# A change to a kernel

A Trainium2 kernel in Tile. Each change is traced through the code before it is run; then its result is given, and at the end why.

## The inputs

From the reference program:

~~~python
D_MODEL = 1024
BATCH = 1
SEQ = 512
DEPTH = 1
DEC_BATCH = 8
DEC_SEQ = 8
PAST_LEN = 2048
PAGE_SIZE = 128
BRANCH_W = D_MODEL // 2
N_BRANCH = 3
RET_HEADS = 4
RET_DV = BRANCH_W // RET_HEADS
RET_DK = RET_DV // 2
RET_W = RET_HEADS * RET_DV
RET_CHUNK = 128
ATT_HEADS = 8
ATT_KV_HEADS = 2
ATT_DH = BRANCH_W // ATT_HEADS
WINDOW = 128
CONV_DIM = BRANCH_W
CONV_W = 3
D_FF = 4 * D_MODEL
D_PLE = 256
EPS = 1e-6
IN_SPLITS = (RET_HEADS * RET_DK, RET_HEADS * RET_DK, RET_W, RET_W,
             ATT_HEADS * ATT_DH, ATT_KV_HEADS * ATT_DH, ATT_KV_HEADS * ATT_DH,
             CONV_DIM, CONV_DIM, CONV_DIM, N_BRANCH * D_MODEL)
N_IN = sum(IN_SPLITS)
kernel_name = 'hybrid_retention_swa_shortconv_decoder_step'
_drawn_inputs = setup_inputs
def setup_inputs(seed: int = 0) -> dict:
    key = jax.random.key(seed)
    ks = jax.random.split(key, 24)
    f32 = jnp.float32
    win = min(WINDOW, PAST_LEN)
    def nrm(k, shape, scale):
        return jax.random.normal(k, shape, f32) * scale
    def gain(k):
        return 1.0 + 0.05 * jax.random.normal(k, (DEPTH, D_MODEL), f32)
    return {
        'x_prompt': nrm(ks[0], (BATCH, SEQ, D_MODEL), 1.0),
        'x_sample': nrm(ks[1], (DEC_BATCH, DEC_SEQ, D_MODEL), 1.0),
        'p_prompt': nrm(ks[2], (DEPTH, BATCH, SEQ, D_PLE), 1.0),
        'p_sample': nrm(ks[3], (DEPTH, DEC_BATCH, DEC_SEQ, D_PLE), 1.0),
        'state_ret': nrm(ks[4], (DEPTH, DEC_BATCH, RET_HEADS, RET_DK, RET_DV), 1.0),
        'cache_win_k': nrm(ks[5], (DEPTH, DEC_BATCH, win, ATT_KV_HEADS, ATT_DH), 1.0),
        'cache_win_v': nrm(ks[6], (DEPTH, DEC_BATCH, win, ATT_KV_HEADS, ATT_DH), 1.0),
        'state_conv': nrm(ks[7], (DEPTH, DEC_BATCH, CONV_W - 1, CONV_DIM), 1.0),
        'g_mix_pre': gain(ks[8]),
        'w_in': nrm(ks[9], (DEPTH, D_MODEL, N_IN), D_MODEL ** -0.5),
        'conv_w': nrm(ks[10], (DEPTH, CONV_W, CONV_DIM), CONV_W ** -0.5),
        'attn_sinks': nrm(ks[11], (DEPTH, ATT_HEADS), 0.5),
        'w_branch': nrm(ks[12], (DEPTH, N_BRANCH, BRANCH_W, D_MODEL), BRANCH_W ** -0.5),
        'w_out': nrm(ks[13], (DEPTH, D_MODEL, D_MODEL), D_MODEL ** -0.5),
        'g_mix_post': gain(ks[14]),
        'g_ffn_pre': gain(ks[15]),
        'w_ff1': nrm(ks[16], (DEPTH, D_MODEL, D_FF), D_MODEL ** -0.5),
        'w_ff2': nrm(ks[17], (DEPTH, D_FF, D_MODEL), D_FF ** -0.5),
        'g_ffn_post': gain(ks[18]),
        'g_ple': gain(ks[19]),
        'w_ple_gate': nrm(ks[20], (DEPTH, D_MODEL, D_MODEL), D_MODEL ** -0.5),
        'w_ple_proj': nrm(ks[21], (DEPTH, D_PLE, D_MODEL), D_PLE ** -0.5),
    }
def setup_inputs(seed=0):
    import zlib
    import numpy as np
    out = dict(_drawn_inputs(seed))
    spreads = {}
    factors = {'attn_sinks': 4.232, 'g_ple': 23.482}
    for name, (base, spread) in spreads.items():
        noise = np.random.default_rng([zlib.crc32(name.encode()), seed]).standard_normal(out[name].shape)
        drawn = base * np.exp(spread * noise) if base else spread * noise
        out[name] = __import__('jax').numpy.asarray(drawn.astype(out[name].dtype))
    for name, factor in factors.items():
        out[name] = (out[name] * factor).astype(out[name].dtype)
    return out
~~~

## The kernel

This version passes the check below.

~~~python
from contextlib import ExitStack
import concourse.bass as bass
import concourse.tile as tile
from concourse import bass_utils, mybir
from concourse._compat import with_exitstack
F32 = mybir.dt.float32
F32R = mybir.dt.float32r
AF = mybir.ActivationFunctionType
ALU = mybir.AluOpType
AX = mybir.AxisListType
P = 128
T = 576
H = 288
NP = 512
EPS = 1e-6
SLOPES = [2.0 ** (-(h + 1)) for h in range(8)]
C_IDENT, C_DMASK, C_QDEC, C_KDEC, C_CDEC, C_DMS, C_QDS, C_KDS, C_DIST, C_ATTS, C_END = (
    0, 128, 640, 1152, 1156, 1158, 1414, 1446, 1478, 1734, 2118)
S_G, S_CW, S_SC, S_SINK, S_SINKS, S_END = 0, 40, 52, 116, 124, 125
def panels():
    out = []
    def cols(name, ms):
        for m in ms:
            out.append([(name, k, m) for k in range(8)])
    cols("rq", range(2))
    cols("rk", range(2))
    cols("rv", range(4))
    cols("rg", range(4))
    for t in range(4):
        cols("cc", [t])
        cols("ch", [t])
        cols("cb", [t])
    for n in ("conv", "ret", "att"):
        if n == "ret":
            cols("ak", [0])
            cols("av", [0])
            cols("aq", range(4))
        for mp in range(4):
            cols("g" + n, [2 * mp])
            out.append([("b" + n, k, m) for m in (2 * mp, 2 * mp + 1) for k in range(4)])
            cols("g" + n, [2 * mp + 1])
    cols("wo", range(8))
    out.append([("pp", k, m) for m in range(4) for k in range(2)])
    for c in range(4):
        cols("f1", range(8 * c, 8 * c + 8))
        out.extend([[("f2", 8 * c + k, m) for k in range(8)] for m in range(8)])
    out.append([("pp", k, m) for m in range(4, 8) for k in range(2)])
    cols("pg", range(8))
    return out
@with_exitstack
def decoder_step(ctx: ExitStack, tc: tile.TileContext, xT, pT, W, consts, smalls, s0q, s0t, ckT, cv,
                 yT, o_rp, o_rs, o_akT, o_avT, o_ck, o_cv, o_conv):
    nc = tc.nc
    V, A, G, PE = nc.vector, nc.scalar, nc.gpsimd, nc.tensor
    cpool = ctx.enter_context(tc.tile_pool(name="cpool", bufs=1))
    big = ctx.enter_context(tc.tile_pool(name="big", bufs=14))
    wst = ctx.enter_context(tc.tile_pool(name="wst", bufs=2))
    whi = ctx.enter_context(tc.tile_pool(name="whi", bufs=3))
    wlo = ctx.enter_context(tc.tile_pool(name="wlo", bufs=3))
    tmp = ctx.enter_context(tc.tile_pool(name="tmp", bufs=5))
    hlf = ctx.enter_context(tc.tile_pool(name="hlf", bufs=3))
    bgt = ctx.enter_context(tc.tile_pool(name="bgt", bufs=5))
    sml = ctx.enter_context(tc.tile_pool(name="sml", bufs=4))
    psum = ctx.enter_context(tc.tile_pool(name="psum", bufs=8, space=bass.MemoryType.PSUM))
    uid = [0]
    def nm(s):
        uid[0] += 1
        return f"{s}{uid[0]}"
    def bigt(dt=F32, s="big"):
        return big.tile([P, 4, T], dt, tag="big", name=nm(s))
    def tmpt(dt=F32):
        return tmp.tile([P, T], dt, tag="tmp", name=nm("tmp"))
    def bgtile(dt=F32):
        return bgt.tile([P, 512], dt, tag="bgt", name=nm("bgt"))
    def bank(s="ps"):
        return psum.tile([P, 512], F32, tag="ps", name=nm(s))
    def halft():
        return hlf.tile([P, H], F32, tag="hlf", name=nm("hlf"))
    class Act8:
        def __init__(self, dt=F32, s="a8", n=2):
            self.t = [bigt(dt, s) for _ in range(n)]
        def __call__(self, k):
            return self.t[k // 4][:, k % 4, :]
    plan = panels()
    wprep = {}
    def prep(j, pieces=1):
        if j >= len(plan) or j in wprep:
            return
        st = wst.tile([P, 8, P], F32, tag="wst", name=nm("wst"))
        hi = whi.tile([P, 8, P], F32R, tag="whi", name=nm("whi"))
        lo = wlo.tile([P, 8, P], F32R, tag="wlo", name=nm("wlo"))
        wprep[j] = (hi, lo)
        n = 8 // pieces
        for q in range(pieces):
            c = slice(n * q, n * q + n)
            nc.sync.dma_start(out=st[:, c, :].rearrange("p k m -> p (k m)"), in_=W[j][:, n * P * q:n * P * q + n * P])
            A.copy(out=hi[:, c, :], in_=st[:, c, :])
            V.tensor_tensor(out=lo[:, c, :], in0=st[:, c, :], in1=hi[:, c, :].bitcast(F32), op=ALU.subtract)
            yield
    pos = [0]
    def need(j):
        for _ in prep(j):
            pass
    def nextw(ahead=2):
        j = pos[0]
        for q in range(j, j + ahead + 1):
            need(q)
        pos[0] += 1
        return wprep.pop(j)
    bg = []
    def pump(n=1):
        for _ in range(n):
            while bg:
                try:
                    next(bg[0])
                    break
                except StopIteration:
                    bg.pop(0)
    def drain():
        while bg:
            pump()
    HS = (slice(0, H), slice(H, T))
    def mm(w, kw, ps, xh, xl, first, last):
        hi, lo = w
        for lhs, rhs, s, e in ((hi, xh, first, False), (hi, xl, False, False), (lo, xh, False, last)):
            for i, p in enumerate(ps):
                if p is not None:
                    PE.matmul(p[:, :H], lhsT=lhs[:, kw, :], rhs=rhs[:, HS[i]], start=s, stop=e)
    def unit(w, xh, xl, kws, ks, half=None):
        ps = [bank("pm") if half in (None, i) else None for i in range(2)]
        n = len(ks)
        for q in range(n):
            mm(w, kws[q], ps, xh(ks[q]), xl(ks[q]), q == 0, q == n - 1)
            if q % 4 == 3:
                pump()
        return ps
    def kgroup(ws, xh, xl, half=None):
        ps = [[bank("pm") if half in (None, i) else None for i in range(2)] for _ in ws]
        for k in range(8):
            for w, p in zip(ws, ps):
                mm(w, k, p, xh(k), xl(k), k == 0, k == 7)
        return ps
    sm = cpool.tile([P, S_END], F32, name="sm")
    A.dma_start(out=sm, in_=smalls)
    X = Act8(F32, "x")
    cst = cpool.tile([P, C_END], F32, name="cst")
    ident = cst[:, C_IDENT:C_IDENT + P]
    ones_d = cpool.tile([P, P], F32, name="ones_d")
    V.memset(ones_d, 1.0 / 1024.0)
    ones_h = cpool.tile([P, P], F32, name="ones_h")
    V.memset(ones_h, 1.0 / 128.0)
    mhalf = cpool.tile([P, 18], F32, name="mhalf")
    V.memset(mhalf, -0.5)
    def gain(i, k):
        return sm[:, S_G + 8 * i + k:S_G + 8 * i + k + 1]
    def rsqrt(v, w, out, c=1.0):
        nb = w // 32
        t1 = tmpt()
        V.transpose(t1[:, :w], v)
        tv = t1[:, :w].rearrange("p (b q) -> p b q", q=32)
        a = sml.tile([P, 18], F32, tag="rs_a", name=nm("rs_a"))
        b = sml.tile([P, 18], F32, tag="rs_b", name=nm("rs_b"))
        d = sml.tile([P, 18], F32, tag="rs_d", name=nm("rs_d"))
        a, b, d = a[:, :nb], b[:, :nb], d[:, :nb]
        V.tensor_scalar(a, tv[:, :, 0], EPS, None, op0=ALU.add)
        G.tensor_tensor(out=b, in0=a, in1=mhalf[:, :nb], op=ALU.pow)
        V.scalar_tensor_tensor(d, b, -0.5 * c, b, op0=ALU.mult, op1=ALU.mult)
        V.tensor_tensor(out=d, in0=d, in1=a, op=ALU.mult)
        t2 = tmpt()
        t2v = t2[:, :w].rearrange("p (b q) -> p b q", q=32)
        V.scalar_tensor_tensor(t2v, d.unsqueeze(2).to_broadcast([P, nb, 32]), 1.5 * c,
                               b.unsqueeze(2).to_broadcast([P, nb, 32]), op0=ALU.add, op1=ALU.mult)
        V.transpose(out, t2[:, :w])
    def stats(sq_sum, rb, i):
        p = bank("pb")
        PE.matmul(p[:, :H], lhsT=ones_d, rhs=sq_sum[:, HS[i]], start=True, stop=True)
        rsqrt(p[:, :H], H, rb[:, HS[i]])
    def sqsum(src, k, acc):
        if k == 0:
            A.activation(acc, src, AF.Square)
        else:
            s = tmpt()
            A.activation(s, src, AF.Square)
            V.tensor_tensor(out=acc, in0=acc, in1=s, op=ALU.add)
    def split_gain(src, gi, k, hi, lo):
        A.activation(hi, src, AF.Copy, scale=gain(gi, k))
        V.scalar_tensor_tensor(lo, src, gain(gi, k), hi.bitcast(F32), op0=ALU.mult, op1=ALU.subtract)
    def split(src, hi, lo):
        A.copy(out=hi, in_=src)
        V.tensor_tensor(out=lo, in0=src, in1=hi.bitcast(F32), op=ALU.subtract)
    def times_r(out, ps, r):
        for i in range(2):
            V.tensor_tensor(out=out[:, HS[i]], in0=ps[i][:, :H], in1=r[:, HS[i]], op=ALU.mult)
    XH, XL = Act8(F32R, "xh"), Act8(F32R, "xl")
    ss = cpool.tile([P, T], F32, tag="ss", name="ss1")
    rb = cpool.tile([P, T], F32, tag="rb", name="rb1")
    for k in range(8):
        A.dma_start(out=X(k), in_=xT[:, k, :])
    first = [prep(0, 4), prep(1, 4)]
    for k in range(8):
        if k % 2 == 0:
            for f in first:
                next(f)
        split_gain(X(k), 0, k, XH(k), XL(k))
    nc.sync.dma_start(out=cst, in_=consts)
    ps_first = kgroup([wprep.pop(0), wprep.pop(1)], XH, XL)
    pos[0] = 2
    for k in range(8):
        sqsum(X(k), k, ss)
    ident_k = list(range(8))
    ps_first.append(unit(nextw(), XH, XL, ident_k, ident_k))
    for i in range(2):
        stats(ss, rb, i)
    def z_unit():
        if ps_first:
            return ps_first.pop(0)
        return unit(nextw(), XH, XL, ident_k, ident_k)
    rq = bigt(F32, "rq")
    rk = bigt(F32, "rk")
    rv = bigt(F32, "rv")
    rg = bigt(F32, "rg")
    G.memset(rq, 0.0)
    for t in range(2):
        ps = z_unit()
        for hh in range(2):
            r = slice(64 * hh, 64 * hh + 64)
            for i in range(2):
                V.tensor_tensor(out=rq[r, 2 * t + hh, HS[i]], in0=ps[i][r, :H], in1=rb[r, HS[i]], op=ALU.mult)
    for t in range(2):
        times_r(rk[:, t, :], z_unit(), rb)
    for t in range(4):
        times_r(rv[:, t, :], z_unit(), rb)
    for t in range(4):
        z = tmpt()
        times_r(z, z_unit(), rb)
        th = tmpt()
        A.activation(th, z, AF.Tanh, scale=0.5)
        V.scalar_tensor_tensor(rg[:, t, :], th, 1.0, z, op0=ALU.add, op1=ALU.mult)
    RH, RL = bigt(F32R, "rh"), bigt(F32R, "rl")
    def ret_out(po, w, c0):
        ov = po[:, :4 * w]
        sq = bgtile()
        A.activation(sq[:, :4 * w], ov, AF.Square)
        yield
        pn = bank("pb")
        PE.matmul(pn[:, :4 * w], lhsT=ones_h, rhs=sq[:, :4 * w], start=True, stop=True)
        rs = bgtile()
        rsqrt(pn[:, :4 * w], 4 * w, rs[:, :4 * w], 0.5)
        t1 = bgtile()
        t1v = t1[:, :4 * w].rearrange("p (h i) -> p h i", h=4)
        V.tensor_tensor(out=t1v, in0=ov.rearrange("p (h i) -> p h i", h=4), in1=rg[:, :, c0:c0 + w], op=ALU.mult)
        V.tensor_tensor(out=t1[:, :4 * w], in0=t1[:, :4 * w], in1=rs[:, :4 * w], op=ALU.mult)
        split(t1v, RH[:, :, c0:c0 + w], RL[:, :, c0:c0 + w])
    def hrow(h):
        return slice(64 * (h % 2), 64 * (h % 2) + 64)
    def ret_gen():
        vt = big.tile([P, 4, T], F32, tag="big", name="vt")
        state = None
        for c in range(4):
            cs = slice(128 * c, 128 * c + 128)
            pv = bank("pb")
            for h in range(4):
                PE.transpose(pv[:, 128 * h:128 * h + 128], rv[:, h, cs], ident)
            vc = vt[:, c, :512]
            A.copy(out=vc, in_=pv)
            pst = bank("pb")
            for h in range(4):
                PE.matmul(pst[:, 128 * h:128 * h + 128], lhsT=rk[:, h // 2, cs], rhs=rq[:, h, cs],
                          start=True, stop=True)
            st = bgtile()
            V.tensor_tensor(out=st, in0=pst, in1=cst[:, C_DMASK:C_DMASK + 512], op=ALU.mult)
            pk = bank("pb")
            for hp in range(2):
                PE.transpose(pk[:, 128 * hp:128 * hp + 128], rk[:, hp, cs], ident)
            kd = bgtile()
            V.tensor_tensor(out=kd[:, :256].rearrange("p (h d) -> p h d", h=4),
                            in0=pk[:, :256].rearrange("p (h d) -> p h d", h=4),
                            in1=cst[:, C_KDEC:C_KDEC + 4].unsqueeze(2).to_broadcast([P, 4, 64]), op=ALU.mult)
            if c:
                qd = bgtile().rearrange("p (h i) -> p h i", h=4)
                V.tensor_tensor(out=qd, in0=rq[:, :, cs],
                                in1=cst[:, C_QDEC:C_QDEC + 512].rearrange("p (h i) -> p h i", h=4), op=ALU.mult)
            yield
            po = bank("pb")
            for h in range(4):
                o = po[:, 128 * h:128 * h + 128]
                PE.matmul(o, lhsT=vc[:, 128 * h:128 * h + 128], rhs=st[:, 128 * h:128 * h + 128], start=True, stop=c == 0)
                if c:
                    PE.matmul(o, lhsT=state[:, h // 2, :], rhs=qd[:, h, :], start=False, stop=True)
            yield
            pu = bank("pb")
            for h in range(4):
                PE.matmul(pu[hrow(h), 128 * (h // 2):128 * (h // 2) + 128], lhsT=kd[:, 64 * h:64 * h + 64],
                          rhs=vc[:, 128 * h:128 * h + 128], start=True, stop=True)
            new = sml.tile([P, 2, P], F32, tag="rstate", name=nm("rstate"), bufs=2)
            if c == 0:
                A.copy(out=new, in_=pu[:, :256].rearrange("p (h e) -> p h e", h=2))
            else:
                for hp in range(2):
                    V.scalar_tensor_tensor(new[:, hp, :], state[:, hp, :], cst[:, C_CDEC + hp:C_CDEC + hp + 1],
                                           pu[:, 128 * hp:128 * hp + 128], op0=ALU.mult, op1=ALU.add)
            state = new
            yield from ret_out(po, 128, 128 * c)
            yield
        G.dma_start(out=o_rp, in_=state)
        ts = slice(NP, T)
        pv = bank("pb")
        for h in range(4):
            PE.transpose(pv[:64, 128 * h:128 * h + 128], rv[:, h, ts], ident)
        vs = bgtile()
        A.copy(out=vs[:64, :], in_=pv[:64, :])
        pst = bank("pb")
        for h in range(4):
            PE.matmul(pst[:64, 64 * h:64 * h + 64], lhsT=rk[:, h // 2, ts], rhs=rq[:, h, ts],
                      start=True, stop=True)
        st = bgtile()
        V.tensor_tensor(out=st[:64, :256], in0=pst[:64, :256], in1=cst[:64, C_DMS:C_DMS + 256], op=ALU.mult)
        qbd = st[:, 256:].rearrange("p (h b g i) -> p h b g i", h=2, b=8, g=2)
        for h in range(4):
            V.tensor_tensor(out=qbd[:, h // 2, :, h % 2, :], in0=rq[:, h, ts].rearrange("p (b i) -> p b i", b=8),
                            in1=cst[:, C_QDS + 8 * h:C_QDS + 8 * h + 8].unsqueeze(1).to_broadcast([P, 8, 8]),
                            op=ALU.mult)
        yield
        pk = bank("pb")
        for hp in range(2):
            PE.transpose(pk[:64, 128 * hp:128 * hp + 128], rk[:, hp, ts], ident)
        ks = bgtile()
        A.copy(out=ks[:64, :256], in_=pk[:64, :256])
        po = bank("pb")
        for h in range(4):
            PE.matmul(po[:, 64 * h:64 * h + 64], lhsT=vs[:64, 128 * h:128 * h + 128], rhs=st[:64, 64 * h:64 * h + 64],
                      start=h == 0, stop=False, skip_group_check=True)
        yield
        pov = po[:, :256].rearrange("p (h b i) -> p h b i", h=4, b=8)
        for hp in range(2):
            for q in range(2):
                s0 = bgtile()
                nc.sync.dma_start(out=s0, in_=s0q[:, hp, 4 * q:4 * q + 4, :].rearrange("p b e -> p (b e)"))
                for b in range(4):
                    PE.matmul(pov[:, 2 * hp:2 * hp + 2, 4 * q + b, :], lhsT=s0[:, 128 * b:128 * b + 128],
                              rhs=qbd[:, hp, 4 * q + b, :, :], start=False, stop=True, skip_group_check=True)
                yield
        yield from ret_out(po, 64, NP)
        yield
        for h in range(4):
            kx = bgtile()
            V.tensor_tensor(out=kx[:64, :].rearrange("p (b d) -> p b d", b=8),
                            in0=ks[:64, 64 * h:64 * h + 64].unsqueeze(1).to_broadcast([64, 8, 64]),
                            in1=cst[:64, C_KDS + 8 * h:C_KDS + 8 * h + 8].unsqueeze(2).to_broadcast([64, 8, 64]),
                            op=ALU.mult)
            s0 = bgtile()
            nc.sync.dma_start(out=s0, in_=s0t[:, h, :])
            yield
            pu = bank("pb")
            PE.matmul(pu, lhsT=vs[:64, 128 * h:128 * h + 128], rhs=kx[:64, :], start=True, stop=True)
            cd = float((1.0 - 2.0 ** (-5.0 - h)) ** 8)
            V.scalar_tensor_tensor(s0, s0, cd, pu, op0=ALU.mult, op1=ALU.add)
            G.dma_start(out=o_rs[:, h, :], in_=s0)
    bg.append(ret_gen())
    CH, CL = bigt(F32R, "ch"), bigt(F32R, "cl")
    co = cpool.tile([P, 4, 18], F32, name="co")
    def conv_tile(t):
        def tap(j):
            return sm[:, S_CW + 3 * t + j:S_CW + 3 * t + j + 1]
        cc = tmpt()
        times_r(cc, z_unit(), rb)
        u = tmp.tile([P, 594], F32, tag="ubuf", name=nm("ubuf"), bufs=1)
        us = u[:, 514:].rearrange("p (b j) -> p b j", j=10)
        G.memset(u[:, 0:2], 0.0)
        G.tensor_copy(out=us[:, :, 0:2], in_=sm[:, S_SC + 16 * t:S_SC + 16 * t + 16].rearrange("p (b j) -> p b j", j=2))
        z = tmpt()
        times_r(z, z_unit(), rb)
        V.tensor_tensor(out=u[:, 2:514], in0=z[:, :NP], in1=cc[:, :NP], op=ALU.mult)
        V.tensor_tensor(out=us[:, :, 2:10], in0=z[:, NP:].rearrange("p (b j) -> p b j", j=8),
                        in1=cc[:, NP:].rearrange("p (b j) -> p b j", j=8), op=ALU.mult)
        y = tmpt()
        for yv, src in ((y[:, :NP], lambda j: u[:, j:j + NP]),
                        (y[:, NP:].rearrange("p (b j) -> p b j", j=8), lambda j: us[:, :, j:j + 8])):
            A.activation(yv, src(0), AF.Copy, scale=tap(0))
            V.scalar_tensor_tensor(yv, src(1), tap(1), yv, op0=ALU.mult, op1=ALU.add)
            V.scalar_tensor_tensor(yv, src(2), tap(2), yv, op0=ALU.mult, op1=ALU.add)
        G.tensor_copy(out=co[:, t, 0:2], in_=u[:, 512:514])
        G.tensor_copy(out=co[:, t, 2:18].rearrange("p (b j) -> p b j", j=2), in_=us[:, :, 8:10])
        cb = tmpt()
        times_r(cb, z_unit(), rb)
        V.tensor_tensor(out=y, in0=y, in1=cb, op=ALU.mult)
        split(y, CH[:, t, :], CL[:, t, :])
    for t in range(4):
        conv_tile(t)
    G.dma_start(out=o_conv, in_=co)
    def grow(g):
        return slice(64 * g, 64 * g + 64)
    def softmax(sv, nh, sink, rec):
        mx = sml.tile([P, 8], F32, tag="mx", name=nm("mx"))[:, :nh]
        nmx = sml.tile([P, 8], F32, tag="nmx", name=nm("nmx"))[:, :nh]
        den = sml.tile([P, 8], F32, tag="den", name=nm("den"))[:, :nh]
        es = sml.tile([P, 8], F32, tag="es", name=nm("es"))[:, :nh]
        V.tensor_reduce(out=mx, in_=sv, axis=AX.X, op=ALU.max)
        V.tensor_tensor(out=mx, in0=mx, in1=sink, op=ALU.max)
        V.tensor_scalar(nmx, mx, -1.0, None, op0=ALU.mult)
        for h in range(nh):
            A.activation(sv[:, h, :], sv[:, h, :], AF.Exp, bias=nmx[:, h:h + 1], accum_out=den[:, h:h + 1])
        V.tensor_tensor(out=es, in0=sink, in1=nmx, op=ALU.add)
        A.activation(es, es, AF.Exp)
        V.tensor_tensor(out=den, in0=den, in1=es, op=ALU.add)
        V.reciprocal(den, den)
        for h in range(nh):
            V.tensor_scalar(sv[:, h, :], sv[:, h, :], den[:, h:h + 1], None, op0=ALU.mult)
    def att_inputs():
        akv = bigt(F32, "akv")
        ak, av = akv[:, 0, :], akv[:, 1, :]
        avt = akv[:, 2:4, :].rearrange("p a b -> p (a b)")
        aq = bigt(F32, "aq")
        times_r(ak, z_unit(), rb)
        G.dma_start(out=o_akT, in_=ak[:, 384:])
        times_r(av, z_unit(), rb)
        G.dma_start(out=o_avT, in_=av[:, 384:])
        for t in range(4):
            ps = z_unit()
            for i in range(2):
                V.scalar_tensor_tensor(aq[:, t, HS[i]], ps[i][:, :H], 0.125, rb[:, HS[i]], op0=ALU.mult, op1=ALU.mult)
        return ak, av, avt, aq
    def att_gen(ak, av, avt, aq):
        AH, AL = ahl
        for q in range(2):
            pv = bank("pb")
            cs = range(4) if q == 0 else range(4, 5)
            for i, c in enumerate(cs):
                w = 128 if c < 4 else 64
                PE.transpose(pv[:w, 128 * i:128 * i + 128], av[:, 128 * c:128 * c + w], ident)
            if q == 0:
                A.copy(out=avt[:, :512], in_=pv)
            else:
                A.copy(out=avt[:64, 512:640], in_=pv[:64, :128])
        sink = sm[:, S_SINK:S_SINK + 8]
        def scores(n):
            w = 128 if n == 0 else 256
            k0 = max(0, 128 * (n - 1))
            s = bigt(F32, "s").rearrange("p a b -> p (a b)")[:, :8 * w].rearrange("p (h k) -> p h k", h=8)
            dist = cst[:, C_DIST + 256 - w:C_DIST + 256]
            for t in range(0, 4, 2):
                p = [bank("pb") for g in range(2)]
                for i in range(2):
                    for g in range(2):
                        PE.matmul(p[g][:, i * w:i * w + w], lhsT=aq[grow(g), t + i, 128 * n:128 * n + 128],
                                  rhs=ak[grow(g), k0:k0 + w], start=True, stop=True)
                for i in range(2):
                    for g in range(2):
                        h = 4 * g + t + i
                        V.scalar_tensor_tensor(s[:, h, :], dist, -SLOPES[h], p[g][:, i * w:i * w + w],
                                               op0=ALU.mult, op1=ALU.add)
                yield
            softmax(s, 8, sink, None)
            return s
        def values(n, s):
            nk = 1 if n == 0 else 2
            po = bank("pb")
            for kh in range(nk):
                chunk = n - nk + 1 + kh
                for g in range(2):
                    pt = bank("pb")
                    for t in range(4):
                        PE.transpose(pt[:, 128 * t:128 * t + 128], s[:, 4 * g + t, 128 * kh:128 * kh + 128], ident)
                    sb = bgtile()
                    A.copy(out=sb, in_=pt)
                    yield
                    PE.matmul(po[grow(g), :], lhsT=avt[:, 128 * chunk + 64 * g:128 * chunk + 64 * g + 64], rhs=sb,
                              start=kh == 0, stop=kh == nk - 1)
            pv = po.rearrange("p (t q) -> p t q", t=4)
            cs = slice(128 * n, 128 * n + 128)
            split(pv, AH[:, :, cs], AL[:, :, cs])
        ckv = [bigt(F32, "ckv").rearrange("p a b -> p (a b)")[:, :2048] for _ in range(1)][0]
        ck = ckv[:, :1024].rearrange("p (b s) -> p b s", b=8)
        cvv = ckv[:, 1024:].rearrange("p (b s) -> p b s", b=8)
        nc.sync.dma_start(out=ck, in_=ckT)
        nc.sync.dma_start(out=cvv, in_=cv)
        aqs = avt[:, 640:896]
        V.tensor_copy(out=aqs.rearrange("p (b t i) -> p t b i", b=8, t=4),
                      in_=aq[:, :, NP:].rearrange("p t (b i) -> p t b i", b=8))
        yield
        sq = [bgtile()[:, :384].rearrange("p (n k) -> p n k", n=2) for _ in range(2)]
        for q in range(2):
            p = bank("pb")
            for n in (2 * q, 2 * q + 1):
                c0 = 192 * (n % 2)
                for j in range(4):
                    b, g = 2 * n + j // 2, j % 2
                    lhs = aqs[grow(g), 32 * b:32 * b + 32]
                    PE.matmul(p[32 * j:32 * j + 32, c0:c0 + 128], lhsT=lhs, rhs=ck[grow(g), b, :], start=True, stop=True,
                              tile_position=(64 * g, 32 * j))
                for j in range(4):
                    b, g = 2 * n + j // 2, j % 2
                    lhs = aqs[grow(g), 32 * b:32 * b + 32]
                    PE.matmul(p[32 * j:32 * j + 32, c0 + 128:c0 + 192], lhsT=lhs, rhs=ak[grow(g), NP:], start=True,
                              stop=True, tile_position=(64 * g, 32 * j))
            pq = p[:, :384].rearrange("p (n k) -> p n k", n=2)
            V.tensor_tensor(out=sq[q][:, :, :128], in0=pq[:, :, :128],
                            in1=cst[:, C_ATTS:C_ATTS + 128].unsqueeze(1).to_broadcast([P, 2, 128]), op=ALU.add)
            V.tensor_tensor(out=sq[q][:, :, 128:], in0=pq[:, :, 128:],
                            in1=cst[:, C_ATTS + 128 + 128 * q:C_ATTS + 256 + 128 * q].rearrange("p (n k) -> p n k", n=2),
                            op=ALU.add)
            softmax(sq[q], 2, sm[:, S_SINKS:S_SINKS + 1].to_broadcast([P, 2]), None)
            yield
        yield
        pt = bank("pb")
        for n in range(4):
            PE.transpose(pt[:, 128 * n:128 * n + 128], sq[n // 2][:, n % 2, :128], ident)
        sc = bgtile()
        A.copy(out=sc, in_=pt)
        pt = bank("pb")
        for n in range(4):
            PE.transpose(pt[:64, 128 * n:128 * n + 128], sq[n // 2][:, n % 2, 128:], ident)
        sn = bgtile()
        A.copy(out=sn[:64, :], in_=pt[:64, :])
        yield
        po = bank("pb")
        snv = sn.rearrange("p (n b g c) -> p n b g c", n=4, b=2, g=2)
        for g in range(2):
            PE.matmul(po[grow(g), :256].rearrange("p (a c) -> p a c", a=8), lhsT=avt[:64, 512 + 64 * g:576 + 64 * g],
                      rhs=snv[:64, :, :, g, :].rearrange("p n b c -> p (n b) c"),
                      start=True, stop=False, skip_group_check=True)
        for b in range(8):
            for g in range(2):
                c0 = 128 * (b // 2) + 64 * (b % 2) + 32 * g
                PE.matmul(po[grow(g), 32 * b:32 * b + 32], lhsT=cvv[:, b, 64 * g:64 * g + 64], rhs=sc[:, c0:c0 + 32],
                          start=False, stop=True, skip_group_check=True)
        pv = po[:, :256].rearrange("p (b t i) -> p t b i", b=8, t=4)
        y = bgtile()
        yv = y[:, :256].rearrange("p (t b i) -> p t b i", t=4, b=8)
        A.copy(out=yv, in_=pv)
        y4 = y[:, :256].rearrange("p (t c) -> p t c", t=4)
        split(y4, AH[:, :, NP:], AL[:, :, NP:])
        G.dma_start(out=o_ck, in_=ck[:, :, 8:])
        G.dma_start(out=o_cv, in_=cvv[8:, :, :])
        prev = None
        for n in range(4):
            s = yield from scores(n)
            if prev is not None:
                yield from values(n - 1, prev)
            prev = s
        yield from values(3, prev)
    acc = Act8(F32, "acc")
    MH, ML = None, None
    bh_bl = {"conv": (CH, CL), "ret": (RH, RL)}
    for n, name in enumerate(("conv", "ret", "att")):
        if n == 1:
            att_in = att_inputs()
            drain()
            ahl = bh_bl["att"] = bigt(F32R, "ah"), bigt(F32R, "al")
            bg.append(att_gen(*att_in))
        if n == 2:
            drain()
            MH, ML = Act8(F32R, "mh"), Act8(F32R, "ml")
        bh, bl = bh_bl[name]
        wb = None
        for m in range(8):
            gps = unit(nextw(), XH, XL, ident_k, ident_k)
            z = tmpt()
            times_r(z, gps, rb)
            A.activation(z, z, AF.Tanh, scale=0.5)
            if m % 2 == 0:
                wb = nextw()
            bps = unit(wb, lambda k: bh[:, k, :], lambda k: bl[:, k, :], [4 * (m % 2) + k for k in range(4)], range(4))
            dst = acc(m) if n == 0 else tmpt()
            for i in range(2):
                V.scalar_tensor_tensor(dst[:, HS[i]], z[:, HS[i]], 1.0, bps[i][:, :H], op0=ALU.add, op1=ALU.mult)
            if n:
                V.tensor_tensor(out=acc(m), in0=acc(m), in1=dst, op=ALU.add)
            if n == 2:
                A.activation(MH(m), acc(m), AF.Copy, scale=0.5)
                V.scalar_tensor_tensor(ML(m), acc(m), 0.5, MH(m).bitcast(F32), op0=ALU.mult, op1=ALU.subtract)
    X1 = Act8(F32, "x1")
    for k in range(8):
        nc.sync.dma_start(out=X1(k), in_=xT[:, k, :])
    pps = []
    def pp_inputs():
        php = bigt(F32R, "php")
        PH, PL = php[:, 0:2, :], php[:, 2:4, :]
        for k in range(2):
            t = tmpt()
            nc.sync.dma_start(out=t, in_=pT[:, k, :])
            A.activation(PH[:, k, :], t, AF.Copy, scale=0.5)
            V.scalar_tensor_tensor(PL[:, k, :], t, 0.5, PH[:, k, :].bitcast(F32), op0=ALU.mult, op1=ALU.subtract)
        return PH, PL
    def pp_unit(w, m, pp, PH, PL):
        ps = unit(w, lambda k: PH[:, k, :], lambda k: PL[:, k, :], [2 * m, 2 * m + 1], range(2))
        for i in range(2):
            A.copy(out=pp[:, m, HS[i]], in_=ps[i][:, :H])
    def addsq(ssx, src, i, first):
        if first:
            A.activation(ssx[:, HS[i]], src, AF.Square)
        else:
            t = halft()
            A.activation(t, src, AF.Square)
            V.tensor_tensor(out=ssx[:, HS[i]], in0=ssx[:, HS[i]], in1=t, op=ALU.add)
    def handover(hin, lin, evac, src, gn, tag):
        php = pp_inputs()
        pp = bigt(F32, "pp")
        pps.append(pp)
        XH, XL = Act8(F32R, "xh" + tag), Act8(F32R, "xl" + tag)
        ra = cpool.tile([P, T], F32, tag="rb", name="ra" + tag)
        rn = cpool.tile([P, T], F32, tag="rn", name="rn" + tag)
        ssn = cpool.tile([P, T], F32, tag="ssn", name="ssn" + tag)
        def residual(i, ks):
            for k in ks:
                h, t = HS[i], halft()
                V.tensor_tensor(out=t, in0=src(k)[:, h], in1=ra[:, h], op=ALU.mult)
                V.tensor_tensor(out=X1(k)[:, h], in0=X1(k)[:, h], in1=t, op=ALU.add)
                split_gain(X1(k)[:, h], gn, k, XH(k)[:, h], XL(k)[:, h])
        def squares(i):
            for k in range(8):
                addsq(ssn, X1(k)[:, HS[i]], i, k == 0)
        w = []
        for q in range(3):
            w.append(nextw())
            evac(5 + q, unit(w[q], hin, lin, ident_k, ident_k, 0), 0)
        for q in range(3):
            ps = unit(w[q], hin, lin, ident_k, ident_k, 1)
            if q == 0:
                stats(evac.ss, ra, 0)
                residual(0, range(0, 3))
            evac(5 + q, ps, 1)
            residual(0, range(3 * q, min(3 * q + 3, 8)) if q else ())
        wp = nextw()
        for m in range(4):
            pp_unit(wp, m, pp, *php)
        stats(evac.ss, ra, 1)
        squares(0)
        w = [nextw(0)]
        pa, pb = [unit(w[0], XH, XL, ident_k, ident_k, 0)], []
        w.append(nextw(0))
        w.append(nextw(0))
        residual(1, range(8))
        pa.append(unit(w[1], XH, XL, ident_k, ident_k, 0))
        stats(ssn, rn, 0)
        pa.append(unit(w[2], XH, XL, ident_k, ident_k, 0))
        squares(1)
        for q in range(3):
            pb.append(unit(w[q], XH, XL, ident_k, ident_k, 1))
        need(pos[0])
        stats(ssn, rn, 1)
        return XH, XL, rn, [[a[0], b[1]] for a, b in zip(pa, pb)]
    mix = Act8(F32, "mix")
    def evac_mix(m, ps, half=None):
        for i in range(2):
            if half in (None, i):
                A.activation(mix(m)[:, HS[i]], ps[i][:, :H], AF.Copy, scale=gain(1, m))
                addsq(evac_mix.ss, ps[i][:, :H], i, m == 0)
    evac_mix.ss = cpool.tile([P, T], F32, tag="ss", name="ss2")
    for m in range(5):
        evac_mix(m, unit(nextw(), MH, ML, ident_k, ident_k))
    XH, XL, rb, ps_first = handover(MH, ML, evac_mix, mix, 2, "2")
    f = Act8(F32, "f")
    def evac_f(m, ps, half=None, c=3):
        for i in range(2):
            if half in (None, i):
                fm = f(m)[:, HS[i]]
                if c == 0:
                    A.copy(out=fm, in_=ps[i][:, :H])
                else:
                    V.tensor_tensor(out=fm, in0=fm, in1=ps[i][:, :H], op=ALU.add)
                if c == 3:
                    addsq(evac_f.ss, fm, i, m == 0)
                    A.activation(fm, fm, AF.Copy, scale=gain(3, m))
    evac_f.ss = cpool.tile([P, T], F32, tag="ss", name="ss4")
    for c in range(4):
        FH, FL = Act8(F32R, "fh"), Act8(F32R, "fl")
        for m in range(8):
            ps = z_unit()
            t = tmpt()
            for i in range(2):
                V.scalar_tensor_tensor(t[:, HS[i]], ps[i][:, :H], 0.0, rb[:, HS[i]], op0=ALU.max, op1=ALU.mult)
            A.activation(FH(m), t, AF.Square)
            V.tensor_tensor(out=t, in0=t, in1=t, op=ALU.mult)
            V.tensor_tensor(out=FL(m), in0=t, in1=FH(m).bitcast(F32), op=ALU.subtract)
        for m in range(8 if c < 3 else 5):
            evac_f(m, unit(nextw(), FH, FL, ident_k, ident_k), None, c)
    XH, XL, rb, ps_first = handover(FH, FL, evac_f, f, 4, "3")
    for m in range(8):
        if m == 7:
            w = nextw()
            ps = [unit(w, XH, XL, ident_k, ident_k, i)[i] for i in range(2)]
        else:
            ps = z_unit()
        z = tmpt()
        for i in range(2):
            zi = z[:, HS[i]]
            V.tensor_tensor(out=zi, in0=ps[i][:, :H], in1=rb[:, HS[i]], op=ALU.mult)
            A.activation(zi, zi, AF.Tanh, scale=0.5)
            V.scalar_tensor_tensor(zi, zi, 1.0, pps[m // 4][:, m % 4, HS[i]], op0=ALU.add, op1=ALU.mult)
            V.tensor_tensor(out=X1(m)[:, HS[i]], in0=X1(m)[:, HS[i]], in1=zi, op=ALU.add)
            nc.sync.dma_start(out=yT[:, m, HS[i]], in_=X1(m)[:, HS[i]])
def _constants():
    import numpy as np
    c = np.zeros((P, C_END), np.float64)
    lg = np.log1p(-np.exp2(-5.0 - np.arange(4)))
    i = np.arange(128)
    c[:, C_IDENT:C_IDENT + P] = np.eye(P)
    diff = i[None, :] - i[:, None]
    for h in range(4):
        c[:, C_DMASK + 128 * h:C_DMASK + 128 * h + 128] = np.where(diff >= 0, np.exp(lg[h] * np.maximum(diff, 0)), 0) / 8
        r = slice(64 * (h % 2), 64 * (h % 2) + 64)
        c[:, C_QDEC + 128 * h:C_QDEC + 128 * h + 128] = np.exp(lg[h] * (i + 1.0))
        c[:, C_KDEC + h] = np.exp(lg[h] * (127.0 - i)) / 8
        c[r, C_CDEC + h // 2] = np.exp(lg[h] * 128)
        j = np.arange(64)
        same = (j[:, None] // 8 == j[None, :] // 8) & (j[None, :] >= j[:, None])
        c[:64, C_DMS + 64 * h:C_DMS + 64 * h + 64] = np.where(
            same, np.exp(lg[h] * np.maximum(j[None, :] - j[:, None], 0)), 0) / 8
        c[:, C_QDS + 8 * h:C_QDS + 8 * h + 8] = np.exp(lg[h] * (np.arange(8) + 1.0))
        c[:64, C_KDS + 8 * h:C_KDS + 8 * h + 8] = np.where(
            j[:, None] // 8 == np.arange(8)[None, :], np.exp(lg[h] * (7.0 - j % 8))[:, None], 0) / 8
    dist = 128 + i[:, None] - np.arange(256)[None, :]
    c[:, C_DIST:C_DIST + 256] = np.where((dist >= 0) & (dist < 128), dist, 1e32)
    for p in range(P):
        j, t, q = p // 32, (p % 32) // 8, p % 8
        slope = SLOPES[4 * (j % 2) + t]
        for n in range(4):
            b = 2 * n + j // 2
            o = C_ATTS + 128 + 64 * n
            dc = 128 + q - i
            c[p, C_ATTS:C_ATTS + 128] = np.where(dc < 128, -slope * dc, -1e30)
            k = np.arange(64)
            dn = q - k % 8
            c[p, o:o + 64] = np.where((k // 8 == b) & (dn >= 0), -slope * dn, -1e30)
    return c.astype(np.float32)
_OUTS = [("yT", (P, 8, T)), ("o_rp", (P, 2, P)), ("o_rs", (P, 4, 512)), ("o_akT", (P, 192)), ("o_avT", (P, 192)),
         ("o_ck", (P, 8, 120)), ("o_cv", (120, 8, P)), ("o_conv", (P, 4, 18))]
def kernel(x_prompt, x_sample, p_prompt, p_sample, state_ret, cache_win_k, cache_win_v, state_conv,
           g_mix_pre, w_in, conv_w, attn_sinks, w_branch, w_out, g_mix_post,
           g_ffn_pre, w_ff1, w_ff2, g_ffn_post, g_ple, w_ple_gate, w_ple_proj):
    import numpy as np
    import concourse.bacc as _bacc
    from concourse.bass_utils import run_bass_kernel_spmd as _run
    a = np.asarray
    def feature_major(xp, xs):
        x = np.concatenate([a(xp).reshape(NP, -1), a(xs).reshape(T - NP, -1)], axis=0)
        return np.ascontiguousarray(x.T.reshape(-1, P, T).transpose(1, 0, 2))
    w = a(w_in)[0]
    heads = [64 * (4 * g + t) + d for t in range(4) for g in range(2) for d in range(64)]
    wb = a(w_branch)[0]
    mats = {
        "rq": w[:, 0:256], "rk": w[:, 256:512], "rv": w[:, 512:1024], "rg": w[:, 1024:1536],
        "aq": w[:, 1536:2048][:, heads], "ak": w[:, 2048:2176], "av": w[:, 2176:2304],
        "cb": w[:, 2304:2816], "cc": w[:, 2816:3328], "ch": w[:, 3328:3840],
        "gret": w[:, 3840:4864], "gatt": w[:, 4864:5888], "gconv": w[:, 5888:6912],
        "bret": wb[0], "batt": wb[1][heads], "bconv": wb[2],
        "wo": a(w_out)[0], "f1": a(w_ff1)[0], "f2": a(w_ff2)[0], "pg": a(w_ple_gate)[0], "pp": a(w_ple_proj)[0],
    }
    plan = panels()
    W = np.empty((len(plan), P, 8, P), np.float32)
    for j, tiles in enumerate(plan):
        for q, (name, k, m) in enumerate(tiles):
            W[j, :, q, :] = mats[name][128 * k:128 * k + 128, 128 * m:128 * m + 128]
    s0 = a(state_ret)[0]
    sinks = a(attn_sinks)[0]
    smalls = np.concatenate(
        [a(g)[0].reshape(8, P).T for g in (g_mix_pre, g_mix_post, g_ffn_pre, g_ffn_post, g_ple)]
        + [a(conv_w)[0].reshape(3, 4, P).transpose(2, 1, 0).reshape(P, 12),
           a(state_conv)[0].reshape(8, 2, 4, P).transpose(3, 2, 0, 1).reshape(P, 64),
           np.broadcast_to(sinks[None, :], (P, 8)),
           np.broadcast_to(sinks.reshape(1, 2, 4, 1), (2, 2, 4, 8)).reshape(P, 1)], axis=1)
    arrays = {
        "xT": feature_major(x_prompt, x_sample),
        "pT": feature_major(a(p_prompt)[0], a(p_sample)[0]),
        "W": W.reshape(len(plan), P, 8 * P),
        "consts": _constants(),
        "smalls": smalls,
        "s0q": s0.reshape(8, 2, 2, 64, P).transpose(2, 3, 1, 0, 4).reshape(P, 2, 8, P),
        "s0t": s0.transpose(3, 1, 0, 2).reshape(P, 4, 512),
        "ckT": a(cache_win_k)[0].reshape(8, P, P).transpose(2, 0, 1),
        "cv": a(cache_win_v)[0].reshape(8, P, P).transpose(1, 0, 2),
    }
    arrays = {n: np.ascontiguousarray(v) for n, v in arrays.items()}
    nc = _bacc.Bacc("TRN2", target_bir_lowering=False, num_devices=1)
    args = [nc.dram_tensor("in_" + n, v.shape, F32, kind="ExternalInput").ap() for n, v in arrays.items()]
    args += [nc.dram_tensor("out_" + n, s, F32, kind="ExternalOutput").ap() for n, s in _OUTS]
    with tile.TileContext(nc) as tc:
        decoder_step(tc, *args)
    r = _run(nc, [{"in_" + n: v for n, v in arrays.items()}], core_ids=[0])
    o = {n: a(r.results[0]["out_" + n]) for n, _ in _OUTS}
    y = o["yT"].transpose(2, 1, 0).reshape(T, 1024)
    win = []
    for new, old in ((o["o_akT"], o["o_ck"].transpose(1, 2, 0)), (o["o_avT"], o["o_cv"].transpose(1, 0, 2))):
        new = new.T
        win.append((new[:128].reshape(1, 1, 128, 2, 64),
                    np.concatenate([old, new[128:].reshape(8, 8, P)], axis=1).reshape(1, 8, 128, 2, 64)))
    conv = o["o_conv"]
    conv_p = conv[:, :, :2].transpose(2, 1, 0).reshape(1, 1, 2, 512)
    conv_s = conv[:, :, 2:].reshape(P, 4, 8, 2).transpose(2, 3, 1, 0).reshape(1, 8, 2, 512)
    ret_p = o["o_rp"].reshape(2, 64, 2, P).transpose(2, 0, 1, 3).reshape(1, 1, 4, 64, P)
    ret_s = o["o_rs"].reshape(P, 4, 8, 64).transpose(2, 1, 3, 0).reshape(1, 8, 4, 64, P)
    outs = (y[:NP].reshape(1, NP, 1024), y[NP:].reshape(8, 8, 1024), ret_p, win[0][0], win[1][0], conv_p,
            ret_s, win[0][1], win[1][1], conv_s)
    return tuple(np.ascontiguousarray(v) for v in outs)
~~~

## The check

Each version is built for the chip and then run in the instruction-level simulator with its race detector on. The run must end, and the outputs must be finite and agree with the reference within bounds. A version can fail by a data race, a semaphore race, a deadlock, NaN or inf, wrong values, a read of memory that it has not written, or a refusal by the build. The simulator fills memory that was never written with NaN and refuses most reads of bytes that still belong to an earlier tile. Tile gives a tile its slot at its first write; tiles of one tag take their slots in the order in which the code first writes them, while other ready work may be reordered; a deadlock over slots is found when the kernel is built.

## Change 1, to the kernel above

~~~diff
--- before.py
+++ after.py
@@ -194,13 +194,16 @@
     XH, XL = Act8(F32R, "xh"), Act8(F32R, "xl")
     ss = cpool.tile([P, T], F32, tag="ss", name="ss1")
     rb = cpool.tile([P, T], F32, tag="rb", name="rb1")
+    first = [prep(0, 2), prep(1, 2)]
     for k in range(8):
-        A.dma_start(out=X(k), in_=xT[:, k, :])
-    first = [prep(0, 4), prep(1, 4)]
-    for k in range(8):
-        if k % 2 == 0:
-            for f in first:
-                next(f)
+        if k in (0, 4):
+            next(first[0])
+        if k in (0, 1):
+            nc.sync.dma_start(out=X(k), in_=xT[:, k, :])
+        elif k % 2 == 0:
+            nc.sync.dma_start(out=X.t[k // 4][:, k % 4:k % 4 + 2, :], in_=xT[:, k:k + 2, :])
+        if k in (0, 4):
+            next(first[1])
         split_gain(X(k), 0, k, XH(k), XL(k))
     nc.sync.dma_start(out=cst, in_=consts)
     ps_first = kgroup([wprep.pop(0), wprep.pop(1)], XH, XL)
@@ -242,6 +245,7 @@
         sq = bgtile()
         A.activation(sq[:, :4 * w], ov, AF.Square)
         yield
+        yield
         pn = bank("pb")
         PE.matmul(pn[:, :4 * w], lhsT=ones_h, rhs=sq[:, :4 * w], start=True, stop=True)
         rs = bgtile()
@@ -281,12 +285,14 @@
                 V.tensor_tensor(out=qd, in0=rq[:, :, cs],
                                 in1=cst[:, C_QDEC:C_QDEC + 512].rearrange("p (h i) -> p h i", h=4), op=ALU.mult)
             yield
+            yield
             po = bank("pb")
             for h in range(4):
                 o = po[:, 128 * h:128 * h + 128]
                 PE.matmul(o, lhsT=vc[:, 128 * h:128 * h + 128], rhs=st[:, 128 * h:128 * h + 128], start=True, stop=c == 0)
                 if c:
                     PE.matmul(o, lhsT=state[:, h // 2, :], rhs=qd[:, h, :], start=False, stop=True)
+            yield
             yield
             pu = bank("pb")
             for h in range(4):
@@ -301,6 +307,7 @@
                                            pu[:, 128 * hp:128 * hp + 128], op0=ALU.mult, op1=ALU.add)
             state = new
             yield from ret_out(po, 128, 128 * c)
+            yield
             yield
         G.dma_start(out=o_rp, in_=state)
         ts = slice(NP, T)
@@ -321,6 +328,7 @@
                             in1=cst[:, C_QDS + 8 * h:C_QDS + 8 * h + 8].unsqueeze(1).to_broadcast([P, 8, 8]),
                             op=ALU.mult)
         yield
+        yield
         pk = bank("pb")
         for hp in range(2):
             PE.transpose(pk[:64, 128 * hp:128 * hp + 128], rk[:, hp, ts], ident)
@@ -331,6 +339,7 @@
             PE.matmul(po[:, 64 * h:64 * h + 64], lhsT=vs[:64, 128 * h:128 * h + 128], rhs=st[:64, 64 * h:64 * h + 64],
                       start=h == 0, stop=False, skip_group_check=True)
         yield
+        yield
         pov = po[:, :256].rearrange("p (h b i) -> p h b i", h=4, b=8)
         for hp in range(2):
             for q in range(2):
@@ -340,7 +349,9 @@
                     PE.matmul(pov[:, 2 * hp:2 * hp + 2, 4 * q + b, :], lhsT=s0[:, 128 * b:128 * b + 128],
                               rhs=qbd[:, hp, 4 * q + b, :, :], start=False, stop=True, skip_group_check=True)
                 yield
+                yield
         yield from ret_out(po, 64, NP)
+        yield
         yield
         for h in range(4):
             kx = bgtile()
@@ -350,6 +361,7 @@
                             op=ALU.mult)
             s0 = bgtile()
             nc.sync.dma_start(out=s0, in_=s0t[:, h, :])
+            yield
             yield
             pu = bank("pb")
             PE.matmul(pu, lhsT=vs[:64, 128 * h:128 * h + 128], rhs=kx[:64, :], start=True, stop=True)
@@ -593,7 +605,7 @@
             t = halft()
             A.activation(t, src, AF.Square)
             V.tensor_tensor(out=ssx[:, HS[i]], in0=ssx[:, HS[i]], in1=t, op=ALU.add)
-    def handover(hin, lin, evac, src, gn, tag):
+    def handover(hin, lin, evac, src, gn, tag, nxt):
         php = pp_inputs()
         pp = bigt(F32, "pp")
         pps.append(pp)
@@ -614,32 +626,49 @@
         for q in range(3):
             w.append(nextw())
             evac(5 + q, unit(w[q], hin, lin, ident_k, ident_k, 0), 0)
+        def later(f, *a):
+            yield
+            f(*a)
+            yield
+        bg.append(later(stats, evac.ss, ra, 0))
+        pump()
         for q in range(3):
             ps = unit(w[q], hin, lin, ident_k, ident_k, 1)
-            if q == 0:
-                stats(evac.ss, ra, 0)
-                residual(0, range(0, 3))
             evac(5 + q, ps, 1)
-            residual(0, range(3 * q, min(3 * q + 3, 8)) if q else ())
+            residual(0, ((), (0, 1), (2, 3))[q])
         wp = nextw()
-        for m in range(4):
-            pp_unit(wp, m, pp, *php)
+        pp_unit(wp, 0, pp, *php)
+        residual(0, (4, 5))
+        pp_unit(wp, 1, pp, *php)
+        residual(0, (6, 7))
+        pp_unit(wp, 2, pp, *php)
         stats(evac.ss, ra, 1)
         squares(0)
+        pp_unit(wp, 3, pp, *php)
         w = [nextw(0)]
         pa, pb = [unit(w[0], XH, XL, ident_k, ident_k, 0)], []
         w.append(nextw(0))
         w.append(nextw(0))
-        residual(1, range(8))
+        residual(1, range(4))
         pa.append(unit(w[1], XH, XL, ident_k, ident_k, 0))
         stats(ssn, rn, 0)
+        residual(1, range(4, 8))
         pa.append(unit(w[2], XH, XL, ident_k, ident_k, 0))
         squares(1)
         for q in range(3):
             pb.append(unit(w[q], XH, XL, ident_k, ident_k, 1))
-        need(pos[0])
-        stats(ssn, rn, 1)
-        return XH, XL, rn, [[a[0], b[1]] for a, b in zip(pa, pb)]
+        if nxt is evac_a:
+            fhl.extend((Act8(F32R, "fh"), Act8(F32R, "fl")))
+        for q in range(3):
+            nxt(q, pa[q], rn, 0)
+        bg.append(later(stats, ssn, rn, 1))
+        pump()
+        p3 = unit(nextw(), XH, XL, ident_k, ident_k)
+        for q in range(3):
+            nxt(q, pb[q], rn, 1)
+        for i in range(2):
+            nxt(3, p3, rn, i)
+        return XH, XL, rn
     mix = Act8(F32, "mix")
     def evac_mix(m, ps, half=None):
         for i in range(2):
@@ -649,7 +678,6 @@
     evac_mix.ss = cpool.tile([P, T], F32, tag="ss", name="ss2")
     for m in range(5):
         evac_mix(m, unit(nextw(), MH, ML, ident_k, ident_k))
-    XH, XL, rb, ps_first = handover(MH, ML, evac_mix, mix, 2, "2")
     f = Act8(F32, "f")
     def evac_f(m, ps, half=None, c=3):
         for i in range(2):
@@ -663,33 +691,41 @@
                     addsq(evac_f.ss, fm, i, m == 0)
                     A.activation(fm, fm, AF.Copy, scale=gain(3, m))
     evac_f.ss = cpool.tile([P, T], F32, tag="ss", name="ss4")
+    def evac_a(m, ps, r, half=None):
+        h = slice(0, T) if half is None else HS[half]
+        t = tmpt()
+        for i in range(2):
+            if half in (None, i):
+                V.scalar_tensor_tensor(t[:, HS[i]], ps[i][:, :H], 0.0, r[:, HS[i]], op0=ALU.max, op1=ALU.mult)
+        A.activation(fhl[0](m)[:, h], t[:, h], AF.Square)
+        V.tensor_tensor(out=t[:, h], in0=t[:, h], in1=t[:, h], op=ALU.mult)
+        V.tensor_tensor(out=fhl[1](m)[:, h], in0=t[:, h], in1=fhl[0](m)[:, h].bitcast(F32), op=ALU.subtract)
+    def evac_y(m, ps, r, i):
+        z = halft()
+        V.tensor_tensor(out=z, in0=ps[i][:, :H], in1=r[:, HS[i]], op=ALU.mult)
+        A.activation(z, z, AF.Tanh, scale=0.5)
+        V.scalar_tensor_tensor(z, z, 1.0, pps[m // 4][:, m % 4, HS[i]], op0=ALU.add, op1=ALU.mult)
+        V.tensor_tensor(out=X1(m)[:, HS[i]], in0=X1(m)[:, HS[i]], in1=z, op=ALU.add)
+        nc.sync.dma_start(out=yT[:, m, HS[i]], in_=X1(m)[:, HS[i]])
+    fhl = []
     for c in range(4):
-        FH, FL = Act8(F32R, "fh"), Act8(F32R, "fl")
-        for m in range(8):
-            ps = z_unit()
-            t = tmpt()
-            for i in range(2):
-                V.scalar_tensor_tensor(t[:, HS[i]], ps[i][:, :H], 0.0, rb[:, HS[i]], op0=ALU.max, op1=ALU.mult)
-            A.activation(FH(m), t, AF.Square)
-            V.tensor_tensor(out=t, in0=t, in1=t, op=ALU.mult)
-            V.tensor_tensor(out=FL(m), in0=t, in1=FH(m).bitcast(F32), op=ALU.subtract)
+        if c == 0:
+            XH, XL, rb = handover(MH, ML, evac_mix, mix, 2, "2", evac_a)
+        else:
+            fhl = [Act8(F32R, "fh"), Act8(F32R, "fl")]
+        for m in range(4 if c == 0 else 0, 8):
+            evac_a(m, unit(nextw(), XH, XL, ident_k, ident_k), rb)
         for m in range(8 if c < 3 else 5):
-            evac_f(m, unit(nextw(), FH, FL, ident_k, ident_k), None, c)
-    XH, XL, rb, ps_first = handover(FH, FL, evac_f, f, 4, "3")
-    for m in range(8):
+            evac_f(m, unit(nextw(), *fhl, ident_k, ident_k), None, c)
+    XH, XL, rb = handover(*fhl, evac_f, f, 4, "3", evac_y)
+    for m in range(4, 8):
         if m == 7:
             w = nextw()
             ps = [unit(w, XH, XL, ident_k, ident_k, i)[i] for i in range(2)]
         else:
-            ps = z_unit()
-        z = tmpt()
+            ps = unit(nextw(), XH, XL, ident_k, ident_k)
         for i in range(2):
-            zi = z[:, HS[i]]
-            V.tensor_tensor(out=zi, in0=ps[i][:, :H], in1=rb[:, HS[i]], op=ALU.mult)
-            A.activation(zi, zi, AF.Tanh, scale=0.5)
-            V.scalar_tensor_tensor(zi, zi, 1.0, pps[m // 4][:, m % 4, HS[i]], op0=ALU.add, op1=ALU.mult)
-            V.tensor_tensor(out=X1(m)[:, HS[i]], in0=X1(m)[:, HS[i]], in1=zi, op=ALU.add)
-            nc.sync.dma_start(out=yT[:, m, HS[i]], in_=X1(m)[:, HS[i]])
+            evac_y(m, ps, rb, i)
 def _constants():
     import numpy as np
     c = np.zeros((P, C_END), np.float64)
~~~

### Trace

**Step 1. The hunks in order.**
- Opening: `prep(0, 4)` becomes `prep(0, 2)`. X loads move to the sync queue, two alone and three in pairs. Touches wst/whi/wlo and X.
- `ret_out` and `ret_gen`: each yield inside them is doubled. Touches how long po, vt, bgt tiles and rq/rk/rv/rg live.
- `handover`: new parameter `nxt`; `later` queued through `bg`; residual, squares and pp_unit reordered; the first four output tiles evacuated inside. Touches tags big, ps, tmp, hlf, rb, rn, ssn.
- `evac_a`, `evac_y`, `fhl`: the inline bodies become functions; `f` and `evac_f.ss` are created before the first handover.
- Closing loops run m from 4, with `unit(nextw(), ...)` for `z_unit()`.

**Step 2. Opening loads.** Does every X(k) get written before `split_gain`? At k=0 and k=1 single loads run. At k=2 the target is `X.t[0][:, 2:4, :]` from `xT[:, 2:4, :]`; at k=4 it is X.t[1] 0:2; at k=6 it is X.t[1] 2:4. The odd k=3, 5, 7 read the second half of an earlier pair. All eight are covered.
Each generator is stepped at k=0 and k=4. With pieces=2, n=4, the column ranges are 0:512 and 512:1024, so both panels are complete before `kgroup` pops them. The generators stay suspended after their last yield, with no statement left to run. The two st tiles fit wst bufs=2.

**Step 3. Yield counts.** Does slower retention work hold a big slot too long? Fourteen slots exist. X is last read by `sqsum`, so it is free. At `acc(0)`: XH, XL 4; rq, rk, rv, rg 4; vt 1; CH, CL 2; RH, RL 2; acc tile 0. That is 14 exactly.
acc tile 1 is first written at m=4 and makes 15 unless vt is gone. Pumps before that write: 12 conv units × 2 = 24, then 3 per m (gate unit two, four-k branch unit one) for m=0..4, giving 39.
A chunk now holds 2+2+2+2 = 8 yields. Chunk 3 starts at resume 25, does po at 27 and `pu`, the last reader of vt, at 29. Resume 29 lies in m=1 of the conv branch, ahead of pump 39 in code. So vt's release depends on nothing behind acc tile 1. The margin shrank, from resume 15 to 29, but holds.

**Step 4. The end of retention.** Yields total 32, then 2 + 2 + 8 + 2 + 2 + 8, giving 56; resume 57 ends it. Pumps before `drain()` are 24 + 24 + 12 (six `att_inputs` units) = 60, so it ends inside `att_inputs`, and the drain catches any rest. akv and aq need two slots while rq..rg are still live: XH, XL 4, four r tiles, RH, RL, acc 2 make 12, and CH, CL were last read by the conv branch's m=7 unit, earlier in code. At most fourteen again, satisfied.

**Step 5. po across more yields.** The sample po now lives through 2 + 8 + 2 yields, while units come and go. Does bank pressure rise to a cycle? At any code point the live banks are po, one unit's two and one of pn or pu. Freed banks serve later tiles, since slots come from a free pool; nothing needed to release po waits on more than eight at once. Its matmuls with `start=False` only meet their own bank, so a unit's start elsewhere cannot clear its bits: the Trainium skill's PSUM page puts the zero region at one 2 KiB bank and the written quadrants. bgt tiles are all requested inside the one active generator, so their order is unchanged, as is rstate's.

**Step 6. `later` and ra half 0.** Is `ra` written before `residual(0, (0, 1))` reads it? bg is empty, drained at n=2. `pump()` reaches the first yield; the q=0 half-1 unit pumps at k=3 and runs `stats(evac.ss, ra, 0)`; k=7 ends it. residual at q=0 gets `()`, and at q=1 k=0,1. The write precedes. Half 0 of evac.ss had its m=5..7 terms added by the first loop. The stats matmul uses another bank than the open group.

**Step 7. Remaining order in `handover`.** residual(0) covers 0,1 / 2,3 / 4,5 / 6,7, then `squares(0)` and the half-0 unit. `stats(evac.ss, ra, 1)` follows all three half-1 evacs. residual(1) runs 0..3 and 4..7 before `squares(1)` and the pb units. rn half 0 is made before `nxt(q, pa[q], rn, 0)`. rn half 1 is made by the pump at k=3 inside p3's unit, before `nxt(q, pb[q], rn, 1)`. pa[q][0] and pb[q][1] are real banks, not the None entries. Banks: at most pa 3 + pb 3, then pb 3 + p3's 2 + stats 1 = 6.

**Step 8. Big slots in the handovers.** First: X1 2, mix 2, MH/ML 4, php, pp, XH/XL 4 = 14. fh/fl come after MH/ML, mix and php have had their last readers.
Second: X1 2, pps[0] 1, f 2, FH/FL 4, php 1 = 10; XH0, XL0 12; pp now comes third at 13; XH1 14; XL1 15. Does XL1 block? It is written at k=4, after the q=2 half-1 unit, the last reader of FH/FL, so four slots come free from work already in code. Closed.

**Step 9. Weights and panels.** Handover takes 3 output panels, pp, 3 next panels, then p3 by `nextw()`, after all uses of the three held panels. whi=3 suffices: j+7..j+9 follow their release. Later m=4..7 take the fifth to eighth panels, in `panels()` order; c>0 takes eight. The removed `need(pos[0])` was only prefetch.

**Step 10. Names and operands.** `evac_a` reads the enclosing `fhl`; `fhl.extend` fills the list before the first `nxt`, and the rebinding for c>0 is in the same scope. Both evac functions exist before a call. `evac_a` with half=i writes and reads only t[:, h]. PSUM enters each vector instruction once. ss4 is created early, but its first write is at c=3, after ss2's last read. The rn and rb tags are likewise rewritten only after their last readers. `evac_y` reads pps[0] for m<4, filled in the first handover, and pps[1] later. hlf tiles die in sequence.

**Step 11. Weighing.** No fault was met. The riskiest new access is acc tile 1's slot, closed by `pu` in chunk 3 at resume 29 against pump 39; next is ra half 0, closed by the pump at `q % 4 == 3`. The arithmetic is unchanged. The forecast is a pass, with leftover risk in slot scheduling.

Verdict before the run: it passes the check (chance of passing: 88 in 100).

### Result

The version passed the check.

## Why change 1 passed

A near version deadlocked:

~~~text
DeadlockException: Deadlock detected!
Tile pb815_6043 (needed by I-6044, InstMatmult from kernel.py::176) is waiting for a slot of tag 'ps' of pool 'psum' (bufs=8); all of that tag's slots are held by pm768_5760, pm776_5811, pm787_5870, pm795_5917, pm796_5942, pm797_5967, pm813_6017, pm814_6018.
Tile whi832_6168 (needed by I-6171, InstTensorCopy from kernel.py::97) is waiting for a slot of tag 'whi' of pool 'whi' (bufs=3); all of that tag's slots are held by whi808_6006, whi811_6012, whi826_6106.
Tile wst843_6291 (needed by I-6294, InstDMACopy from kernel.py::96) is waiting for a slot of tag 'wst' of pool 'wst' (bufs=2); all of that tag's slots are held by wst831_6167, wst837_6229.
[cut]
~~~

From that version to this one (the hunks that bear on the fault; 2 others are left out):

~~~diff
--- before.py
+++ after.py
@@ -215,10 +215,5 @@
     for i in range(2):
         stats(ss, rb, i)
-    waiting = []
     def z_unit():
-        if waiting:
-            ps_first.append(unit(nextw(), XH, XL, ident_k, ident_k))
-            drain()
-            waiting.clear()
         if ps_first:
             return ps_first.pop(0)
@@ -663,9 +658,16 @@
         for q in range(3):
             pb.append(unit(w[q], XH, XL, ident_k, ident_k, 1))
-        need(pos[0])
+        if nxt is evac_a:
+            fhl.extend((Act8(F32R, "fh"), Act8(F32R, "fl")))
+        for q in range(3):
+            nxt(q, pa[q], rn, 0)
         bg.append(later(stats, ssn, rn, 1))
         pump()
-        waiting.append(1)
-        return XH, XL, rn, [[a[0], b[1]] for a, b in zip(pa, pb)]
+        p3 = unit(nextw(), XH, XL, ident_k, ident_k)
+        for q in range(3):
+            nxt(q, pb[q], rn, 1)
+        for i in range(2):
+            nxt(3, p3, rn, i)
+        return XH, XL, rn
     mix = Act8(F32, "mix")
     def evac_mix(m, ps, half=None):
@@ -691,31 +692,39 @@
                     A.activation(fm, fm, AF.Copy, scale=gain(3, m))
     evac_f.ss = cpool.tile([P, T], F32, tag="ss", name="ss4")
+    def evac_a(m, ps, r, half=None):
+        h = slice(0, T) if half is None else HS[half]
+        t = tmpt()
+        for i in range(2):
+            if half in (None, i):
+                V.scalar_tensor_tensor(t[:, HS[i]], ps[i][:, :H], 0.0, r[:, HS[i]], op0=ALU.max, op1=ALU.mult)
+        A.activation(fhl[0](m)[:, h], t[:, h], AF.Square)
+        V.tensor_tensor(out=t[:, h], in0=t[:, h], in1=t[:, h], op=ALU.mult)
+        V.tensor_tensor(out=fhl[1](m)[:, h], in0=t[:, h], in1=fhl[0](m)[:, h].bitcast(F32), op=ALU.subtract)
+    def evac_y(m, ps, r, i):
+        z = halft()
+        V.tensor_tensor(out=z, in0=ps[i][:, :H], in1=r[:, HS[i]], op=ALU.mult)
+        A.activation(z, z, AF.Tanh, scale=0.5)
+        V.scalar_tensor_tensor(z, z, 1.0, pps[m // 4][:, m % 4, HS[i]], op0=ALU.add, op1=ALU.mult)
+        V.tensor_tensor(out=X1(m)[:, HS[i]], in0=X1(m)[:, HS[i]], in1=z, op=ALU.add)
+        nc.sync.dma_start(out=yT[:, m, HS[i]], in_=X1(m)[:, HS[i]])
+    fhl = []
     for c in range(4):
-        FH, FL = Act8(F32R, "fh"), Act8(F32R, "fl")
-        for m in range(8):
-            ps = z_unit()
-            t = tmpt()
-            for i in range(2):
-                V.scalar_tensor_tensor(t[:, HS[i]], ps[i][:, :H], 0.0, rb[:, HS[i]], op0=ALU.max, op1=ALU.mult)
-            A.activation(FH(m), t, AF.Square)
-            V.tensor_tensor(out=t, in0=t, in1=t, op=ALU.mult)
-            V.tensor_tensor(out=FL(m), in0=t, in1=FH(m).bitcast(F32), op=ALU.subtract)
+        if c == 0:
+            XH, XL, rb = handover(MH, ML, evac_mix, mix, 2, "2", evac_a)
+        else:
+            fhl = [Act8(F32R, "fh"), Act8(F32R, "fl")]
+        for m in range(4 if c == 0 else 0, 8):
+            evac_a(m, unit(nextw(), XH, XL, ident_k, ident_k), rb)
         for m in range(8 if c < 3 else 5):
-            evac_f(m, unit(nextw(), FH, FL, ident_k, ident_k), None, c)
-    XH, XL, rb, ps_first = handover(FH, FL, evac_f, f, 4, "3")
-    for m in range(8):
+            evac_f(m, unit(nextw(), *fhl, ident_k, ident_k), None, c)
+    XH, XL, rb = handover(*fhl, evac_f, f, 4, "3", evac_y)
+    for m in range(4, 8):
         if m == 7:
             w = nextw()
             ps = [unit(w, XH, XL, ident_k, ident_k, i)[i] for i in range(2)]
         else:
-            ps = z_unit()
-        z = tmpt()
+            ps = unit(nextw(), XH, XL, ident_k, ident_k)
         for i in range(2):
-            zi = z[:, HS[i]]
-            V.tensor_tensor(out=zi, in0=ps[i][:, :H], in1=rb[:, HS[i]], op=ALU.mult)
-            A.activation(zi, zi, AF.Tanh, scale=0.5)
-            V.scalar_tensor_tensor(zi, zi, 1.0, pps[m // 4][:, m % 4, HS[i]], op0=ALU.add, op1=ALU.mult)
-            V.tensor_tensor(out=X1(m)[:, HS[i]], in0=X1(m)[:, HS[i]], in1=zi, op=ALU.add)
-            nc.sync.dma_start(out=yT[:, m, HS[i]], in_=X1(m)[:, HS[i]])
+            evac_y(m, ps, rb, i)
 def _constants():
     import numpy as np
~~~

The easiest place to break is bank pressure at the end of `handover`. Six half-outputs wait there, three in `pa` and three in `pb`. `p3` takes two more banks, and the queued `stats(ssn, rn, 1)`, pumped inside its unit, takes one with `bank("pb")`. Nine banks are too many for `bufs=8`.

The near version did that. `z_unit` issued `ps_first.append(unit(nextw(), XH, XL, ident_k, ident_k))` and `drain()` before it handed out the first of the six. Its message matches: six single banks, the pair `pm813_6017` and `pm814_6018`, and `pb815_6043` waiting for a slot; by count of the printed lines, `kernel.py::176` is the matmul in `stats`. The evacuations came later in code. They likely could not overtake: their `tmpt` tiles are first written after the two that `rsqrt` takes, and the check section says that tiles of one tag are first written in code order. The whi and wst waits are likely knock-on.

Here `nxt(q, pa[q], rn, 0)` stands before `bg.append(later(stats, ssn, rn, 1))` and `p3`. It needs only half 0 of `rn`, already made by `stats(ssn, rn, 0)`, so three banks free first: 3 + 2 + 1 = 6. The `pb` banks need half 1, which the pump makes inside `p3`'s unit.

On a chip. No chip run of this version is shown, and a pass in the simulator leaves that open.

The trace in hindsight. The forecast was right. Step 7 decided it: it puts the half-0 evacuation after `stats(ssn, rn, 0)` and counts "pb 3 + p3's 2 + stats 1 = 6", which recounts correctly. Step 11 ranked the acc slot as riskiest, while the near version's run points to the PSUM banks. Step 5 is false in words: "At any code point the live banks are po, one unit's two and one of pn or pu". `pv`, `pst` and `pk` also take banks, before `po` exists, and in `handover` six outputs wait; the limit of eight still holds. Recounted as right: resumes 29 and 57, pumps 39 and 60, the fourteen and fifteen big slots. The pass settles the doubt about slot scheduling in the build. No step rested on left-out lines.

To carry over. When a change holds matmul results in PSUM across a queued statistics step, count held banks plus the next unit's plus the statistic's own against `bufs`, and check that code evacuates enough of them before that step's first write.
